# A change to a kernel

A Trainium2 kernel in raw Bass. Each change is traced through the code before it is run; then its result is given, and at the end why.

## The inputs

From the reference program:

~~~python
D_MODEL = 1024
BATCH = 1
SEQ = 256
DEPTH = 2
HEAD_DIM = 64
MIX_WIDTH = D_MODEL
A_HEADS = 4
DIFF_QK_DIM = HEAD_DIM // 2
DIFF_V_DIM = HEAD_DIM
B_HEADS = 6
C_HEADS = 6
DILATED_PATTERNS = ((128, 1), (512, 4), (2048, 16))
Q_BLOCK = 128
ROPE_THETA = 10000.0
D_FF = 2816
CONV_WIDTH = 3
NORM_EPS = 1e-6
SUBLN_EPS = 1e-5
FORGET_BIAS_INIT = 4.0
A_Q = A_HEADS * 2 * DIFF_QK_DIM
A_K = A_HEADS * 2 * DIFF_QK_DIM
A_V = A_HEADS * DIFF_V_DIM
B_W = B_HEADS * HEAD_DIM
C_W = C_HEADS * HEAD_DIM
IN_COLS = A_Q + A_K + A_V + 3 * B_W + 3 * C_W + C_HEADS
GRID_W = 64
EPS = 1e-6
NA_HEADS = 6
NA_WIN_H = 8
NA_WIN_W = 16
A_WIDTH = NA_HEADS * HEAD_DIM
MLA_HEADS = 6
MLA_Q_RANK = 256
MLA_KV_RANK = 128
MLA_NOPE = 64
MLA_ROPE = 32
MLA_QK = MLA_NOPE + MLA_ROPE
MLA_V = 64
B_WIDTH = MLA_HEADS * MLA_V
CONV_GROUPS = 4
CONV_CH = CONV_GROUPS * HEAD_DIM
CONV_W = 3
C_WIDTH = CONV_CH
D_MIX = A_WIDTH + B_WIDTH + C_WIDTH
IN_COLS_2 = sum(IN_SIZES)
N_EXPERTS = 16
EXPERT_FF = 1024
def setup_inputs(seed=0):
    out = dict(first_inputs(seed))
    for name, value in second_inputs(seed + 1).items():
        if name != "x":
            out[name + "_2"] = value
    return out
def setup_inputs(seed=0):
    import zlib
    import numpy as np
    out = dict(_drawn_inputs(seed))
    spreads = {}
    factors = {'g_attn': 3.952,
     'diff_lambda': 3.565,
     'subln_g': 5.825,
     'g_mlp': 3.276,
     'conv_b': 4.23,
     'q_norm_a_2': 3.117,
     'k_norm_a_2': 3.32,
     'cq_norm_2': 3.652,
     'q_norm_b_2': 3.806,
     'k_norm_b_2': 3.653,
     'b_router_2': 8.0}
    for name, (base, spread) in spreads.items():
        noise = np.random.default_rng([zlib.crc32(name.encode()), seed]).standard_normal(out[name].shape)
        drawn = base * np.exp(spread * noise) if base else spread * noise
        out[name] = jnp.asarray(drawn.astype(out[name].dtype))
    for name, factor in factors.items():
        out[name] = (out[name] * factor).astype(out[name].dtype)
    return out
~~~

## The kernel

This version passes the check below. Parts that the changes do not touch are left out, as marked.

~~~python
import math
import numpy as np
import concourse.bass as bass
from concourse import mybir
from contextlib import ExitStack
F32 = mybir.dt.float32
ALU = mybir.AluOpType
ACT = mybir.ActivationFunctionType
AX = mybir.AxisListType
P = 128
T = 256
NC_ = T // P
D = 1024
KD = D // P
# ... lines 15 to 25 left out
EXP, CAP, EFF = 16, 32, 1024
# ... lines 27 to 44 left out
HALVED = 3
# ... lines 46 to 96 left out
GROUPS = EXP // EG
B2_N = B2_HEAD + GROUPS * G_TILES
PAIR = 2
G_SLOTS = SLOTS + PAIR
G_PAIRS = G_SLOTS // PAIR
UNITS = KD // PAIR
GROUP_UNITS = G_TILES // PAIR
LAST_UNIT = GROUPS * GROUP_UNITS - 1
assert G_TILES % G_SLOTS == 0 and SLOTS == 6 and B2_HEAD == SLOTS + PAIR and KD % PAIR == 0
TAB = {}
def _tab():
    at = 0
    for name, n in (("E", 384), ("ones", P), ("half", 28), ("lead", 1), ("colmask", GRID), ("cosM", 64), ("sinM", 64),
                    ("iota", CAP), ("fold", EXP), ("invN", 6), ("inv64", 24), ("invC", 4), ("inv96", 24), ("invD", 2), ("eps5", 8),
# ... lines 111 to 121 left out
C2 = {"norm_mix": (0, 8), "norm_ffn": (8, 8), "out_norm": (16, 8), "cq": (24, 2), "ckv": (26, 1), "qn": (27, 1),
# ... lines 123 to 152 left out
B2_COUNT = {
# ... lines 154 to 161 left out
    "b2_taps_ready": 1, "b2_shifts_done": 1, "b2_shifts_read": 1,
    "b2_conv_ready": 1, "b2_head_flipped": MLH, "b2_head_ready": MLH,
    "b2_mixed_sumsq": 2, "b2_mixed_rstd": 2,
    "b2_mixed_ready": 1,
# ... lines 166 to 175 stand in the diff
}
NORMS1 = 2 * DEPTH
STREAM_COUNT = {
    "b1_sumsq": 4 * NORMS1, "b1_normed": 2 * NORMS1, "b1_stream_flipped": 4 * NORMS1, "b1_stream_by_act": 8 * NORMS1,
# ... lines 180 to 186 stand in the diff
}
COUNTS = {**B1_COUNT, **STREAM_COUNT, **B2_COUNT, **G_COUNT, **SHARED_COUNT}
HEAD_LOADED = ("head_or_row_loaded", "head_or_left_loaded", "head_loaded")
ONCE = ("cols_loaded", "x_loaded", "first_tab_loaded", *HEAD_LOADED, "rows_loaded", "gate_bias", "csil", "rpb_loaded",
        "rpb_copied", "router_loaded", "pads_cleared", "fin_gain", "fin_sumsq", "fin_mean", "fin_rstd", "fin_scaled", "out_stored")
MISCOUNT = []
class Count:
    def __init__(self, sems, turn, counts, step, block=0):
        self.sems, self.turn, self.counts, self.step, self.block = sems, turn, counts, step, block
        self.sent, self.last = {}, None
    def at(self, name, k):
        if self.turn is None:
            return self.sems[name], k
        per = self.counts[name]
        if name in SHARED_COUNT:
            return self.sems[name], sum(per[:self.turn + self.block]) + k
        return self.sems[name], (sum(per[:self.turn]) if isinstance(per, tuple) else self.turn * per) + k
    def up(self, name=None):
        name = name or self.step
        self.sent[name] = self.sent.get(name, 0) + 1
        self.last = (name, self.sent[name])
        return self.sems[name]
    def own(self):
        return self.at(*self.last)
# ... lines 211 to 216 left out
def two_blocks(nc, a, out):
    ctx = ExitStack()
    with ctx:
# ... lines 220 to 222 left out
        router = sb("router", [P, DEPTH * KD * EXP + EXP])
# ... lines 224 to 230 left out
        after_b1 = fixed[:, 80:80 + PAIR * EFF]
        assert NLIVE <= 80 and 80 + PAIR * EFF <= o + P + NFG + 2 * NR1
# ... lines 233 to 241 left out
        ps = [ctx.enter_context(nc.psum_tensor(f"ps{i}", [P, N], F32)) for i in range(8)]
        small = {}
        at = [0]
# ... lines 245 to 282 left out
        aff = sm_("aff", 32)
        affe = sm_("affe", 32)
        slot = sm_("slot", 32)
# ... lines 286 to 288 left out
        m8 = sm_("m8", 8)
# ... lines 290 to 296 left out
        E = tb("E")
        ident = E[:, P:2 * P]
        ones = tb("ones")
        tri = tb("tri")
        causal, mult = tb("causal"), tb("mult")
# ... lines 302 to 326 left out
        xsT = wide[:, 2048:3072].rearrange("p (k s) -> p k s", k=KD)
# ... lines 328 to 335 left out
        rsel = pT[:, 0, 0:256]
        rcum = pT[:, 0, 256:512]
# ... lines 338 to 355 left out
            seen[b1_slot(t)] += 32 if tile[1] == "up" else 16
            B1_ARR.append(seen[b1_slot(t)])
        for l in range(DEPTH):
# ... lines 359 to 362 left out
            for n in range(GROUPS * G_TILES // PAIR):
# ... lines 364 to 369 left out
        def g_loaded(L, g, j):
            if isinstance(g, int):
                n = (g * G_TILES + j) // PAIR
                return arrived[pair_slot(n)], G_ARR[L][n]
            n = (G_TILES + j) // PAIR
# ... lines 375 to 386 left out
        def pair_at(n):
            i = pair_slot(n)
            return extra[:, 0:PAIR * TILE] if i == SLOTS else ring[:, i:i + PAIR, :].rearrange("p s m -> p (s m)")
        def unit_long(n):
            q = n % GROUP_UNITS
            if q // UNITS == 2:
                return q % UNITS < UNITS // 2
            return n >= GROUP_UNITS or q >= UNITS + UNITS // 2
        def unit_whole(n):
            return n >= GROUP_UNITS and n % GROUP_UNITS < 2 * UNITS
        def unit_part(n):
            r = n % UNITS
            if unit_whole(n):
                return range(r, r + 1), range(KD)
            if unit_long(n):
                e, k = EG // 2 * (r % 2), 2 * PAIR * (r // 2)
                return range(e, e + EG // 2), range(k, k + 2 * PAIR)
            return range(EG), range(PAIR * r, PAIR * (r + 1))
        def expert_row(n, e, k):
            es, ks = unit_part(n)
            i, q = e - es[0], k - ks[0]
            if pair_slot(n) == SLOTS + 1:
                return once[i][:, q * EFF:(q + 1) * EFF]
            if n == G_PAIRS + 1 and i == EG - 1:
# ... lines 411 to 417 stand in the diff
            return cols[:, o + i:o + i + n]
        def r1(l, name):
            o, n = R1[name]
            return rows[:, l * NR1 + o:l * NR1 + o + n]
        def c2(l, name, i=0, n=1):
            o, _ = C2[name]
            o += 8 + l * NC2
            return cols[:, o + i:o + i + n]
# ... lines 426 to 473 left out
                return tile_done, b1_used(B1_AT[(1, "up", j)])
# ... lines 475 to 515 left out
        def _(sp):
# ... lines 517 to 522 left out
            def half_in(i, ks, sem):
                t = FAST + i
                src = a["w_in"][0, :, IN1_ORDER[i] * N:(IN1_ORDER[i] + 1) * N].rearrange("(k p) n -> p k n", p=P)
                sp.dma_start(slot_at(t).rearrange("p (k n) -> p k n", k=KD)[:, ks, :], src[:, ks, :]).then_inc(sem, 16)
# ... lines 527 to 546 left out
            for t, (L, kind, j) in enumerate(B1_TILES):
                if t < FAST + HALVED:
                    continue
                if (L, kind, j) == (0, "up", 4):
# ... lines 551 to 553 left out
                    sp.dma_start(router[:, 0:DEPTH * KD * EXP].rearrange("p (l k n) -> p l k n", n=EXP, k=KD),
# ... lines 555 to 587 left out
            for L in range(DEPTH):
                s = Count(sems, L, COUNTS, None, DEPTH)
                def head_tile(t):
# ... lines 591 to 593 left out
                    else:
                        sp.wait_ge(tile_done, g_used(L - 1, 0, GROUPS * G_TILES - 1 - PAIR * (3 - t // 2)))
# ... lines 596 to 614 left out
                def pair_rows(n):
                    g, q = n // GROUP_UNITS, n % GROUP_UNITS
                    w = (a["w_gate_2"], a["w_up_2"], a["w_down_2"])[q // UNITS]
                    es, ks = unit_part(n)
                    first = L * EXP + g * EG + es[0]
                    return w[first:first + len(es)].rearrange("e (p k) n -> p e k n", k=KD)[:, :, ks[0]:ks[0] + len(ks), :]
# ... lines 621 to 623 left out
                def row_part(i):
                    n = G_PAIRS + 1
                    sp.dma_start(pair_at(n).rearrange("p (e k m) -> p e k m", e=EG, k=PAIR)[:, 0:EG - 1, i, :],
# ... lines 627 to 657 left out
                sp.wait_ge(*s.at("b2_out_flipped", 5))
                sp.wait_ge(*s.at("b2_mixed_sumsq", 2))
                once_part(1)
                sp.wait_ge(tile_done, b2_used(L, 7))
# ... lines 662 to 668 stand in the diff
                    row_part(i)
                for n in range(G_PAIRS + 2, GROUPS * G_TILES // PAIR):
                    sp.wait_ge(tile_done, g_used(L, 0, PAIR * pair_before(n) + PAIR - 1))
                    if n < LAST_UNIT:
                        pair(n)
                last = pair_at(LAST_UNIT).rearrange("p (e k m) -> p k e m", e=EG, k=PAIR)
                rows_ = pair_rows(LAST_UNIT).rearrange("p e k m -> p k e m")
                sp.dma_start(last[:, 0, :, :], rows_[:, 0, :, :]).then_inc(sems["head_or_row_loaded"], 16)
                sp.dma_start(last[:, 1, :, 0:N], rows_[:, 1, :, 0:N]).then_inc(sems["head_or_left_loaded"], 16)
                sp.dma_start(last[:, 1, :, N:EFF], rows_[:, 1, :, N:EFF]).then_inc(arrived[pair_slot(LAST_UNIT)], 16)
# ... lines 679 to 685 left out
        def _(pe):
# ... lines 687 to 698 left out
            def flip(s, pre, m, blocks):
# ... lines 700 to 702 left out
                for i, (c, kc) in enumerate(blocks):
                    last = nc.tensor.transpose(ps[6 + m % 2][:, i * P:(i + 1) * P],
                                               sm[:, m % 3, i * P:(i + 1) * P], ident)
# ... lines 706 to 717 left out
            def flip_raw(L, c):
                pe.wait_ge(*x_ready(L, c, 1))
                for hf in range(2):
                    for q in range(4):
                        k = 4 * hf + q
                        last = nc.tensor.transpose(ps[4 + 2 * c + hf][:, q * P:(q + 1) * P], x[:, c, k * P:(k + 1) * P], ident)
                    last.then_inc(mix[L].up("b2_x_flipped"), 1)
            stream = Count(sems, None, COUNTS, "b1_normed")
            def flip_stream(n, c):
                pe.wait_ge(*stream.at("b1_normed", 2 * n + c + 1))
                for hf in range(2):
                    for q in range(4):
                        last = nc.tensor.transpose(ps[4 + 2 * c + hf][:, q * P:(q + 1) * P], by_chunk(4 * hf + q, c), ident)
# ... lines 731 to 734 left out
            for L in range(DEPTH):
                s = Count(sems, L, COUNTS, "dve_step")
                def modulation(q):
# ... lines 738 to 745 left out
                    if i // 2 in (2, 5):
                        last = mm(ps[b][:, :], ones, acc[:, q % 2, :], start=True, stop=True)
                    else:
                        for n in range(4):
                            last = mm(ps[b][:, n:n + 1], acc[:, q % 2, n * P:(n + 1) * P], ones[:, 0:1],
# ... lines 751 to 776 left out
                def linear1(i, j, c, ks=range(KD)):
                    w = min(N, IN1 - j * N)
                    t = B1_AT[(L, "in", j)]
                    if c == 0:
                        if ks[-1] < KD - 1 and i < HALVED:
# ... lines 782 to 787 left out
                    for k in ks:
                        last = mm(ps[bank1(i, c)][:, 0:w], h8[:, k, c * P:(c + 1) * P], wt[:, k, 0:w],
                                  start=k == 0, stop=k == KD - 1)
                    if ks[-1] < KD - 1:
# ... lines 792 to 796 left out
                def unread(n):
                    for _ in range(n):
                        mm(ps[COL_BANK[1]][:, :], ident, tab[:, 0:N], start=True, stop=True)
# ... lines 800 to 830 left out
                def qk_flip(u):
                    if u >= 2:
                        pe.wait_ge(*s.at("b1_qk_ready", u - 1))
                    for i in range(4):
# ... lines 835 to 837 left out
                        last = nc.tensor.transpose(ps[6 + u % 2][:, i * P:(i + 1) * P],
                                                   proj1[:, c, col:col + P], ident)
# ... lines 840 to 853 left out
                def score1(p):
                    if p >= 2:
                        pe.wait_ge(*s.at("att_max_ready", 2 * p - 2))
                    if PAIRS1[p][0] == "C":
                        for e in range(2):
                            hd = 2 * PAIRS1[p][1] + e
                            pick = ident[32 * e:32 * e + CH, 32 * e + hd:32 * e + hd + 1].to_broadcast([CH, P])
# ... lines 861 to 869 left out
                def flip1(p):
                    if p < AH:
                        if p >= 2:
                            pe.wait_ge(*copied1(s, p - 2, 0))
                        if p >= 1:
                            n = N if p == 1 else T
                            mm(ps[6 + p % 2][:, 0:n], ident, tab[:, 0:n], start=True, stop=True)
                        pe.wait_ge(*s.at("b1_weighted", p + 1))
                        for i in range(3):
                            last = nc.tensor.transpose(ps[6 + p % 2][:, i * P:(i + 1) * P],
                                                       pr1[:, (2 * p + 1) % 4, i * P:(i + 1) * P], ident)
# ... lines 881 to 943 left out
                if L == 0:
                    for i, j in enumerate(IN1_ORDER):
                        ks = high if i < HALVED else range(KD)
# ... lines 947 to 956 left out
                        if i == LAST_IN:
# ... lines 958 to 963 left out
                            ks = high
# ... lines 965 to 1074 left out
                def up(j, o, n):
                    wt = slot_at(B1_AT[(L, "up", j)]).rearrange("p (k n) -> p k n", k=KD)
                    for half in (1, 0):
                        for f in range(2):
                            for k in range(KD):
                                w = half * 256 + f * P
                                last = mm(ps[2 * (j % 2) + half][:, f * T + o:f * T + o + n], wt[:, k, w:w + P],
                                          h8[:, k, o:o + n], start=k == 0, stop=k == KD - 1)
                    if o + n == T:
                        last.then_inc(tile_done, 1)
# ... lines 1085 to 1171 left out
            for L in range(DEPTH):
# ... lines 1173 to 1205 left out
                for u, blocks in enumerate(((0, 1), (2,))):
                    for i, b in enumerate(blocks):
                        for c in range(2):
                            last = nc.tensor.transpose(ps[6 + u][:, i * T + c * P:i * T + (c + 1) * P],
                                                       proj2[:, c, CQ2 + b * P:CQ2 + (b + 1) * P], ident)
# ... lines 1211 to 1237 left out
                for u in range(3):
                    if u == 2:
                        pe.wait_ge(*s.at("b2_block_ready", 3))
                    for i in range(4):
                        b, c = 2 * u + i // 2, i % 2
                        last = nc.tensor.transpose(ps[6 + u % 2][:, i * P:(i + 1) * P],
                                                   proj2[:, c, b * P:(b + 1) * P], ident)
# ... lines 1245 to 1262 left out
                def head_flip(m):
# ... lines 1264 to 1270 left out
                    for i in range(4):
                        src = (qb, kb)[i // 2][:, i % 2, h * MQK:(h + 1) * MQK]
                        last = nc.tensor.transpose(ps[m % 2][0:MQK, i * P:(i + 1) * P], src, ident)
# ... lines 1274 to 1280 left out
                for m in range(MAPS2 + 1):
# ... lines 1282 to 1289 left out
                    if m == MAPS2:
# ... lines 1291 to 1293 left out
                        for i, (_, _, col) in enumerate(NEAR):
                            for c in range(2):
                                o = (i % 2) * T + c * P
                                last = nc.tensor.transpose(ps[(0, 1, 6)[i // 2]][:, o:o + P], proj2[:, c, col:col + P], ident)
# ... lines 1298 to 1304 left out
                def out2(bank, parts, c, n, some=slice(None)):
                    wt = slot2(B2_AT[("out", n)]).rearrange("p (k n) -> p k n", k=KD)
                    for k, at_, _ in parts[some]:
                        last = mm(ps[bank][:, :], h8[:, at_, c * P:(c + 1) * P], wt[:, k, :],
# ... lines 1309 to 1316 left out
                for i, (_, _, col) in enumerate(FAR):
                    for c in range(2):
                        o = ((i + 1) % 2) * T + c * P
                        last = nc.tensor.transpose(ps[6 + (i + 1) // 2][:, o:o + P], proj2[:, c, col:col + P], ident)
# ... lines 1321 to 1329 left out
                def flip_rows(c, halves=(0, 1)):
                    for hf in halves:
                        pe.wait_ge(*s.at("b2_mixer_added", 2 * c + hf + 1))
                        for q in range(4):
                            k = 4 * hf + q
                            last = nc.tensor.transpose(ps[4 - 4 * c + hf][:, q * P:(q + 1) * P], x[:, c, k * P:(k + 1) * P], ident)
                        last.then_inc(s.up("b2_x_flipped"), 1)
                def route(c, ks=range(KD)):
                    for k in ks:
                        o, w = 32 * (k % 4), (L * KD + k) * EXP
                        last = mm(ps[2][o:o + 32, c * P:(c + 1) * P], router[:, w:w + 32], h8[:, k, c * P:(c + 1) * P],
                                  start=k < 4, stop=k >= 4)
                    return last
                def logits(c):
                    pe.wait_ge(*s.at("b2_router_read", c + 1))
                    mm(ps[3][:, c * EXP:(c + 1) * EXP], rl[:, c, :], tb("fold"), start=True, stop=True)\
# ... lines 1346 to 1352 stand in the diff
                        mm(ps[bank][:, 0:cols_], ident, tab[:, 0:cols_], start=True, stop=True)
                out2(6, FAR, 1, 0, slice(0, 2))
                flip_rows(0)
                out2(6, FAR, 1, 0, slice(2, 3)).then_inc(tile_done, 1)
# ... lines 1357 to 1370 left out
                warm(7, 1, T)
                pe.wait_ge(*s.at("b2_logits_ready", 1))
                logits(1)
                flip_affinity(0)
                warm(7, 1)
# ... lines 1376 to 1402 stand in the diff
                                for j in range(4):
                                    o = 2 * P * j
                                    last = mm(ps[2 * part + e // 2][j * CAP:(j + 1) * CAP, e % 2 * 2 * P:(e % 2 + 1) * 2 * P],
                                              xsT[:, k, e * CAP:(e + 1) * CAP], expert_row(n0, e, k)[:, o:o + 2 * P],
                                              start=k == 0 and e % 2 == 0, stop=k == KD - 1 and e % 2 == 1)
                            if n0 == 0:
                                last.then_inc(tile_done, 1)
                        if n0:
                            last.then_inc(tile_done, PAIR)
                def outer(g, units):
                    for r in units:
                        q = 2 * UNITS + r
                        n0 = (g if isinstance(g, int) else 1) * GROUP_UNITS + q
                        es, ks = unit_part(n0)
                        if q >= GROUP_UNITS - 2:
                            warm(0, (2, 5)[q - GROUP_UNITS + 2])
                        pe.wait_ge(*g_loaded(L, g, PAIR * q))
                        for k in ks:
                            for n in range(2):
                                for e in es:
                                    last = mm(ps[6 + n][e * CAP:(e + 1) * CAP, :], hidT[:, e, k, :],
                                              expert_row(n0, e, k)[:, n * N:(n + 1) * N],
                                              start=k == 0, stop=k == KD - 1)
                        last.then_inc(tile_done, PAIR)
                def scatter(s, c, n):
                    mm(ps[4 - 2 * c + n][:, :], pgT[:, c, :], ysb[:, n * N:(n + 1) * N], start=True, stop=True)\
                        .then_inc(s.up("g_scatter_done"), 1)
                def group_head(g):
                    s = Count(sems, L * GROUPS + g, COUNTS, "g_dve_step")
# ... lines 1432 to 1450 stand in the diff
                        last = nc.tensor.transpose(ps[6][:, c * P:(c + 1) * P],
                                                   selG[:, c, :, :].rearrange("p e s -> p (e s)"), ident)
                    last.then_inc(s.up("g_weights_flipped"), 1)
                    inner(s, g, 0, range(1, UNITS))
                    inner(s, g, 1)
# ... lines 1456 to 1459 left out
                    outer(g, range(1, UNITS - 1))
                    return s.sent
                def group_tail(g, sent):
                    s = Count(sems, L * GROUPS + g, COUNTS, "g_dve_step")
                    s.sent = dict(sent)
                    outer(g, range(UNITS - 1, UNITS))
# ... lines 1466 to 1470 left out
                def last_tail(sent):
                    s = Count(sems, L * GROUPS + GROUPS - 1, COUNTS, "g_dve_step")
                    s.sent = dict(sent)
                    es, ks = unit_part(LAST_UNIT)
                    def last_row(k, n):
                        for e in es:
                            i = mm(ps[6 + n][e * CAP:(e + 1) * CAP, :], hidT[:, e, k, :],
# ... lines 1478 to 1480 left out
                    last_row(ks[0], 0)
                    last_row(ks[0], 1)
                    pe.wait_ge(sems["head_or_left_loaded"], 16 * (L + 2))
                    last_row(ks[1], 0).then_inc(tile_done, 1)
                    pe.wait_ge(*s.at("g_result_by_act", 1))
                    scatter(s, 0, 0)
                    pe.wait_ge(*g_loaded(L, GROUPS - 1, G_TILES - PAIR))
                    last_row(ks[1], 1).then_inc(tile_done, 1)
# ... lines 1489 to 1499 left out
        def _(act):
# ... lines 1501 to 1529 left out
            for L in range(DEPTH):
                s = Count(sems, L, COUNTS, "act_step")
# ... lines 1532 to 1674 left out
            mix = [Count(sems, l, COUNTS, "act_step", DEPTH) for l in range(DEPTH)]
# ... lines 1676 to 1683 left out
            def evac_raw(L, c):
                s = mix[L]
                act.wait_ge(*s.at("b2_x_flipped", 2 * c + 1))
                for k in range(4):
                    last = av(h8[:, k, c * P:(c + 1) * P], ps[4 + 2 * c][:, k * P:(k + 1) * P], ACT.Copy,
                              scale=gmix[:, k:k + 1] if L == 0 else c2(L, "norm_mix", k))
# ... lines 1690 to 1697 left out
            for L in range(DEPTH):
# ... lines 1699 to 1731 left out
                for u, blocks in enumerate(((0, 1), (2,))):
                    act.wait_ge(*s.at("b2_block_flipped", u + 1))
                    for i, b in enumerate(blocks):
                        av(cT[:, b, :], ps[6 + u][:, i * T:(i + 1) * T], ACT.Copy,
                           scale=c2(L, "cq", b) if b < 2 else c2(L, "ckv"))\
# ... lines 1737 to 1771 left out
                for u in range(3):
                    act.wait_ge(*s.at("b2_block_flipped", u + 3))
                    for i in range(2):
                        b = 2 * u + i
                        src = ps[6 + u % 2][:, i * T:(i + 1) * T]
                        if b < 3:
                            av(qT[:, b, :], src, ACT.Copy, scale=c2(L, "qn")).then_inc(s.up("b2_block_ready" if i else None), 1)
# ... lines 1779 to 1801 left out
                def gained(parts, bank, o, name):
                    for i, (k, at_, _) in enumerate(parts):
                        av(h8[:, at_, :], ps[bank][:, o + i * T:o + (i + 1) * T], ACT.Copy, scale=c2(L, "out_norm", k))\
# ... lines 1805 to 1832 left out
                def affinity_exp(c):
                    act.wait_ge(*s.at("b2_logits_ready", c + 1))
                    av(affe[:, c * EXP:(c + 1) * EXP], aff[:, c * EXP:(c + 1) * EXP], ACT.Exp,
# ... lines 1836 to 1844 left out
                router_copy(1)
                affinity_exp(1)
                ffn_norm(0)
                ffn_norm(1)
# ... lines 1849 to 1855 stand in the diff
                        i.then_inc(s.up("g_rows_by_act" if q == 3 else None), 1)
                    act.wait_ge(*s.at("g_weights_flipped", 1))
                    av(pgT[:, :, :], ps[6][:, 0:256].rearrange("p (c t) -> p c t", c=2), ACT.Copy)\
                        .then_inc(s.up("g_weights_ready"), 1)
# ... lines 1860 to 1869 left out
        def _(pool):
# ... lines 1871 to 1880 left out
            gp.memset(router[:, DEPTH * KD * EXP:(DEPTH * KD + 1) * EXP], 0.0).then_inc(sems["pads_cleared"], 1)
# ... lines 1882 to 1889 left out
            for L in range(DEPTH):
                s = Count(sems, L, COUNTS, "pool_step")
# ... lines 1892 to 1903 left out
                if L == 0:
                    pool.wait_ge(sems["cols_loaded"], 16)
                    pool.wait_ge(sems["router_loaded"], 16)
                    for l in range(DEPTH):
                        v = router[:, l * KD * EXP:(l + 1) * KD * EXP].rearrange("p (k n) -> p k n", k=KD)
                        gain = cols[:, NCOLS - (DEPTH - l) * KD:NCOLS - (DEPTH - l - 1) * KD]
                        gp.tensor_tensor(v, v, gain.unsqueeze(2).to_broadcast([P, KD, EXP]), ALU.mult)\
# ... lines 1911 to 1931 left out
            for L in range(DEPTH):
                s = Count(sems, L, COUNTS, "pool_step", DEPTH)
# ... lines 1934 to 1945 left out
                gp.tensor_tensor(nb, nb, cm, ALU.add).then_inc(s.up("b2_bias_ready"), 1)
# ... lines 1947 to 1976 left out
        def _(dve):
            tt, ts, stt = nc.vector.tensor_tensor, nc.vector.tensor_scalar, nc.vector.scalar_tensor_tensor
            cp = nc.vector.tensor_copy
            nc.vector.memset(ssm, 0.0).then_inc(sems["pads_cleared"], 1)
            def settle(s):
                dve.wait_ge(*s.own())
                cp(pad[:, 0:1], tb("half")[:, 0:1]).then_inc(s.up(), 1)
# ... lines 1984 to 2003 left out
            mix = [Count(sems, l, COUNTS, "dve_step", DEPTH) for l in range(DEPTH)]
# ... lines 2005 to 2009 left out
            def evac_raw(L, c):
                s = mix[L]
                dve.wait_ge(*s.at("b2_x_flipped", 2 * c + 2))
                for k in range(4, 8):
                    last = ts(h8[:, k, c * P:(c + 1) * P], ps[5 + 2 * c][:, (k - 4) * P:(k - 3) * P],
                              gmix[:, k:k + 1] if L == 0 else c2(L, "norm_mix", k), None, ALU.mult)
                last.then_inc(s.up("b2_x_by_dve"), 1)
            stream = Count(sems, None, COUNTS, "b1_normed")
            def norm_stream(n, c):
# ... lines 2019 to 2022 left out
                ts(xn[:, c, :], x[:, c, :], rsn[:, c:c + 1], 32.0, ALU.mult, ALU.mult).then_inc(stream.up("b1_normed"), 1)
            def evac_stream(n, c, base):
                dve.wait_ge(*stream.at("b1_stream_flipped", 4 * n + 2 * c + 2))
                for q in range(4, 8):
                    ts(h8[:, q, c * P:(c + 1) * P], ps[5 + 2 * c][:, (q - 4) * P:(q - 3) * P],
# ... lines 2028 to 2034 left out
            for L in range(DEPTH):
                s = Count(sems, L, COUNTS, "dve_step")
                def accumulate(q, ks=range(KD)):
# ... lines 2038 to 2044 left out
                    if ks[0] == 0:
                        ts(acc[:, q % 2, :], wt[:, 0, :], csil[:, 0:1], None, ALU.mult).then_inc(s.up(), 1)
                    for k in ks[ks[0] == 0:]:
# ... lines 2048 to 2074 left out
                def raw_copy(q):
# ... lines 2076 to 2078 left out
                    cp(acc[:, 1, :], ps[RAW_BANK[q]][:, :]).then_inc(s.up("b1_mod_raw_dve"), 1)
# ... lines 2080 to 2084 left out
                if L == 0:
                    dve.wait_ge(*stream.at("b1_stream_flipped", 4))
                    cp(h8[:, 4:8, P:T], ps[7][:, :].rearrange("p (k t) -> p k t", k=4)).then_inc(s.up("b1_raw_copied"), 1)
# ... lines 2088 to 2106 left out
                def lam_dots():
# ... lines 2108 to 2113 left out
                    ts(sgain, cc1(L, "subln"), lcur[:, 1:2], None, ALU.mult).then_inc(s.up(), 1)
# ... lines 2115 to 2164 left out
                def inverse(p, e):
# ... lines 2166 to 2169 left out
                    if n > SCALED:
                        dve.wait_ge(*s.own())
                        for c, (o, w) in enumerate(CAUSAL_KEYS):
                            v = pr1[:, m % 4, o:o + w]
                            ts(v, v, r2[:, c:c + 1], None, ALU.mult).then_inc(s.up("b1_weighted" if c else None), 1)
                def copy1(p):
# ... lines 2176 to 2179 left out
                    cp(pT1[:, m % 4, :], ps[7][:, 0:3 * P]).then_inc(s.up("b1_probsT_by_dve"), 1)
                def out1(p):
# ... lines 2182 to 2188 left out
                    else:
                        cp(h8[:, head_block(p), :], src[:, 0:T]).then_inc(s.up("att_out_read"), 1)
# ... lines 2191 to 2195 left out
                def forget_gate():
# ... lines 2197 to 2201 left out
                    ts(fa, fz, -1.0, 0.0, ALU.mult, ALU.max).then_inc(s.up(), 1)
# ... lines 2203 to 2256 left out
                if L == 0:
                    for i, j in enumerate(IN1_ORDER):
# ... lines 2259 to 2266 left out
                        cp(proj1[:, 1, j * N:j * N + w], ps[6 if i == 2 else 2 * (i % 2) + 1][:, 0:w]).then_inc(s.up("b1_proj_by_dve"), 1)
# ... lines 2268 to 2350 left out
                ts(h8[:, 0, :], ps[0][:, 0:T], sgain, None, ALU.mult).then_inc(s.up("b1_heads_by_dve"), 1)
                out1(NP1 - 1)
                def residual(bank, c, n, gate, name, i):
                    tmp = sm[:, i % 3, :]
                    tt(tmp, ps[bank][:, :], gates[:, 2 * gate + n, :], ALU.mult).then_inc(s.up(), 1)
# ... lines 2356 to 2374 left out
                    dve.wait_ge(tile_done, b1_used(B1_AT[(L, "up", j)]))
# ... lines 2376 to 2398 left out
                    dve.wait_ge(tile_done, b1_used(B1_AT[(1, "up", 1)]))
# ... lines 2400 to 2507 left out
                if L == DEPTH - 1:
                    tt(gmix, c2(0, "norm_mix", 0, 8), cols[:, NLIVE - 8:NLIVE], ALU.mult).then_inc(sems["fin_gain"], 1)
# ... lines 2510 to 2514 left out
                cp(both, down_done(1)).then_inc(s.up(), 1)
# ... lines 2516 to 2557 left out
            for L in range(DEPTH):
# ... lines 2559 to 2564 left out
                ts(kgain, tb("rows64"), c2(L, "kn"), None, ALU.mult).then_inc(s.up(), 1)
# ... lines 2566 to 2570 left out
                def latent_mean(q, scratch):
# ... lines 2572 to 2578 left out
                    ts(v, v, 1.0 / MQK, 1e-6, ALU.mult, ALU.add).then_inc(s.up("b2_latent_mean"), 1)
# ... lines 2580 to 2594 left out
                def project_read(i):
# ... lines 2596 to 2599 left out
                    ts(proj2[:, 1, o:o + w], ps[2 * (i % 2) + 1][:, 0:w], rmix[:, 1:2], None, ALU.mult)\
# ... lines 2601 to 2604 left out
                for c in range(2):
                    cp(k6(kb, c)[:, :, 64:96],
# ... lines 2607 to 2610 left out
                for hf in range(2):
                    dve.wait_ge(*s.at("b2_latent_done", hf + 3))
                    ts(qb[:, 1, hf * 288:(hf + 1) * 288], ps[5 + 2 * hf][:, 0:288], rsc[:, 2:3], None, ALU.mult)\
                        .then_inc(s.up("b2_latent_by_dve"), 1)
                project_read(2)
                for hf in range(2):
                    dve.wait_ge(*s.at("b2_latent_done", hf + 7))
                    v = ps[5 + 2 * hf][:, 0:384].rearrange("p (h n) -> p h n", h=3)
                    ts(kb[:, 1, hf * 288:(hf + 1) * 288].rearrange("p (h n) -> p h n", h=3)[:, :, 0:64],
                       v[:, :, 0:64], rsc[:, 3:4], None, ALU.mult).then_inc(s.up(), 1)
                    ts(vb[:, 1, 3 * hf:3 * hf + 3, :], v[:, :, 64:128], rsc[:, 3:4], None, ALU.mult)\
                        .then_inc(s.up("b2_latent_by_dve"), 1)
                for c in range(2):
# ... lines 2624 to 2628 left out
                    ts(v, v, 1.0 / HD, 1e-6, ALU.mult, ALU.add).then_inc(s.up("b2_head_mean"), 1)
# ... lines 2630 to 2643 left out
                dve.wait_ge(*s.at("b2_bias_ready", 1))
                def mask2(m):
# ... lines 2646 to 2654 left out
                    else:
                        ts(dst, src, mp["scale"], None, ALU.mult).then_inc(s.up(), 1)
# ... lines 2657 to 2660 left out
                def mixed_scale(parts):
                    dve.wait_ge(*s.at("b2_mixed_rstd", 1))
                    for c in range(2):
                        for q in parts:
                            o, n = MIXED[q]
                            v = proj2[:, c, o:o + n]
                            ts(v, v, rsm[0][:, 3 * c + q:3 * c + q + 1], None, ALU.mult)\
                                .then_inc(s.up("b2_mixed_ready" if (c, q) == (1, 1) else None), 1)
                def gained(parts, bank, o, name):
                    for i, (k, at_, _) in enumerate(parts):
                        ts(h8[:, at_, :], ps[bank][:, o + i * T:o + (i + 1) * T], c2(L, "out_norm", k), None, ALU.mult)\
# ... lines 2672 to 2705 left out
                def evac_rows(c):
                    dve.wait_ge(*s.at("b2_x_flipped", c + 6))
                    cp(h8[:, 4 - 4 * c:8 - 4 * c, c * P:(c + 1) * P], ps[5 - 5 * c][:, :].rearrange("p (k t) -> p k t", k=4))\
                        .then_inc(s.up("b2_x_by_dve"), 1)
                def logits_read(c):
                    v = aff[:, c * EXP:(c + 1) * EXP]
# ... lines 2712 to 2716 left out
                    stt(v, ps[3][:, c * EXP:(c + 1) * EXP], rff[:, c:c + 1], r2(L, "router"), ALU.mult, ALU.add)\
# ... lines 2718 to 2721 left out
                def affinity(c):
# ... lines 2723 to 2725 left out
                    ts(aff[:, c * EXP:(c + 1) * EXP], affe[:, c * EXP:(c + 1) * EXP], rd2[:, c:c + 1], None, ALU.mult)\
# ... lines 2727 to 2742 left out
                ffn_mean(1)
                logits_read(0)
                affinity(0)
                logits_read(1)
# ... lines 2747 to 2770 stand in the diff
                    s3 = slot.rearrange("p (c e) -> p c e", c=2)
# ... lines 2772 to 2788 stand in the diff
                        hv = hid[:, n * N:(n + 1) * N]
                        tt(hv, ps[2 + n][:, :], hv, ALU.mult).then_inc(s.up(), 1)
                        dve.wait_ge(*s.own())
                        nc.vector.transpose(hidT[:, 2 * n:2 * n + 2, :, :],
# ... lines 2793 to 2800 left out
                    cp(ysb[:, N:2 * N], ps[7][:, :]).then_inc(s.up("g_result_by_dve"), 1)
# ... lines 2802 to 2813 left out
def table():
# ... lines 2815 to 2820 left out
    put("ones", np.ones((P, P), np.float32))
# ... lines 2822 to 2849 left out
    put("iota", np.tile(np.arange(1, CAP + 1, dtype=np.float32)[None, :], (P, 1)))
# ... lines 2851 to 2856 left out
    put("fold", (p[:, None] % 32 == np.arange(EXP)[None, :]).astype(np.float32))
# ... lines 2858 to 2860 left out
def kernel(**inputs):
# ... lines 2862 to 2888 left out
    for n in ("w_gate_2", "w_up_2", "w_down_2"):
        arrays[n] = i[n].reshape(DEPTH * EXP, D, EFF)
# ... lines 2891 to 2896 left out
~~~

## The check

Each version is built for the chip and then run in the instruction-level simulator with its race detector on. The run must end, and the outputs must be finite and agree with the reference within bounds. A version can fail by a data race, a semaphore race, a deadlock, NaN or inf, wrong values, a read of memory that it has not written, or a refusal by the build. The simulator fills memory that was never written with NaN and refuses most reads of bytes that still belong to an earlier tile. The race detector takes semaphore waits and drains, with what follows from them, as order. Queue order serves between TensorE's matmuls and transposes, except in the row-tile case below; on another engine it does not order a compute instruction's write after an earlier compute instruction's read, whatever the distance. It also counts as data races, when nothing orders them, two engines on one PSUM bank and 32-partition quadrant, reads included; two matmuls from different row tiles of one tiling mode into one bank and quadrant; and two Pool instructions in which different Q7 cores both read or both write the same 16 partitions, the cores being counted from each operand's start partition. A wait on an engine's compute instruction covers its earlier compute instructions. Most reads of SBUF or PSUM bytes last written under another tensor's name are refused, padding included.

## Change 1, to the kernel above

~~~diff
--- before.py
+++ after.py
@@ -166,10 +166,10 @@
     "b2_mixer_added": 4, "b2_ffn_sumsq": 4, "b2_ffn_mean": 2, "b2_ffn_rstd": 2, "b2_ffn_normed": 2,
     "b2_router_done": 2, "b2_router_read": 2,
     "b2_logits_done": 2, "b2_logits_ready": 2, "b2_affinity_exps": 2, "b2_affinity_ready": 2,
-    "b2_affinity_flipped": 2, "b2_slots_ready": 5, "b2_slots_flipped": 1, "b2_bias_ready": 1,
+    "b2_affinity_flipped": 2, "b2_slots_ready": 6, "b2_slots_flipped": 2, "b2_bias_ready": 1,
 }
 G_COUNT = {
-    "g_dve_step": 6, "g_act_step": 3, "g_chosen": 1, "g_weighted": 1, "g_rows_done": 3, "g_rows_by_dve": 2,
+    "g_dve_step": 4, "g_act_step": 3, "g_chosen": 2, "g_weighted": 1, "g_rows_done": 4, "g_rows_by_dve": 3,
     "g_rows_by_act": 1, "g_weights_flipped": 1, "g_weights_ready": 1, "g_gate_silu": 2,
     "g_hidden_flipped": 2, "g_result_by_act": 1, "g_result_by_dve": 1,
     "g_scatter_done": 4, "g_scatter_added": 4,
@@ -180,7 +180,7 @@
     "b1_stream_by_dve": 8 * NORMS1, "b1_square_mean": 2 * NORMS1, "b1_rstd": 2 * NORMS1,
 }
 SHARED_COUNT = {
-    "dve_step": (301, 201, 91, 91), "act_step": (25, 25, 32, 32), "pool_step": (13, 13, 11, 9),
+    "dve_step": (301, 201, 86, 86), "act_step": (25, 25, 32, 32), "pool_step": (13, 13, 11, 9),
     **{"att_" + name: (n, n, MAPS2, MAPS2) for name, n in (
         ("scores_done", NP1), ("max_ready", 2 * NP1), ("probs_ready", 2 * NP1),
         ("probs_flipped", 2 * NP1 - AH), ("probsT_ready", NP1), ("values_done", NP1), ("out_read", NP1))},
@@ -411,7 +411,7 @@
                 return after_b1[:, q * EFF:(q + 1) * EFF]
             return pair_at(n)[:, (i * len(ks) + q) * EFF:(i * len(ks) + q + 1) * EFF]
         def row_bank(k):
-            return 7 if k < 2 else 4 + k // 4
+            return (7, 6, 4, 4, 5, 5, 5, 5)[k]
         def cc1(l, name, i=0, n=1):
             o, _ = C1[name]
             o += NLIVE + l * NC1
@@ -662,7 +662,7 @@
                 pair(3)
                 sp.wait_ge(*s.at("b2_router_done", 2))
                 once_part(2)
-                sp.wait_ge(*s.at("b2_slots_flipped", 1))
+                sp.wait_ge(*s.at("b2_slots_flipped", 2))
                 once_part(3)
                 for i in range(PAIR):
                     sp.wait_ge(tile_done, g_used(L, 0, i))
@@ -1346,7 +1346,7 @@
                         .then_inc(s.up("b2_logits_done"), 1)
                 def flip_affinity(c):
                     pe.wait_ge(*s.at("b2_affinity_ready", c + 1))
-                    nc.tensor.transpose(ps[4 + 2 * c][0:EXP, 0:P], aff[:, c * EXP:(c + 1) * EXP], ident)\
+                    nc.tensor.transpose(ps[4][0:EXP, c * P:(c + 1) * P], aff[:, c * EXP:(c + 1) * EXP], ident)\
                         .then_inc(s.up("b2_affinity_flipped"), 1)
                 def warm(bank, n, cols_=N):
                     for i in range(n):
@@ -1376,27 +1376,31 @@
                 warm(7, 1, P)
                 flip_affinity(1)
                 warm(7, 1)
-                for r in range(CAP // 8):
+                for r in range(CAP // 8 - 1):
                     pe.wait_ge(*s.at("b2_slots_ready", r + 1))
                     warm(7, 1)
+                def flip_slots(v, o):
+                    for c in range(2):
+                        last = nc.tensor.transpose(ps[5][:, o + c * EXP:o + (c + 1) * EXP], v[0:EXP, c * P:(c + 1) * P],
+                                                   ident[0:EXP, 0:EXP])
+                    last.then_inc(s.up("b2_slots_flipped"), 1)
                 pe.wait_ge(*s.at("b2_slots_ready", CAP // 8 + 1))
-                mm(ps[5][:, 0:1], ones, ones[:, 0:1], start=True, stop=True)
-                for c in range(2):
-                    last = nc.tensor.transpose(ps[5][:, c * EXP:(c + 1) * EXP], rcum[0:EXP, c * P:(c + 1) * P],
-                                               ident[0:EXP, 0:EXP])
-                last.then_inc(s.up("b2_slots_flipped"), 1)
-                warm(7, 1, T)
+                flip_slots(rsel, 2 * EXP)
+                warm(7, 1, P)
+                pe.wait_ge(*s.at("b2_slots_ready", CAP // 8 + 2))
+                flip_slots(rcum, 0)
+                warm(7, 1, P)
                 pe.wait_ge(*s.at("b2_ffn_normed", 2))
                 s.end()
-                def inner(s, g, part, units=range(UNITS)):
+                def inner(s, g, part, units=range(UNITS), rows_=None):
                     for r in units:
                         q = part * UNITS + r
                         n0 = (g if isinstance(g, int) else 1) * GROUP_UNITS + q
                         es, ks = unit_part(n0)
                         pe.wait_ge(*g_loaded(L, g, PAIR * q))
                         if n0 == 1:
-                            pe.wait_ge(*s.at("g_rows_by_dve", 2))
-                        for k in ks:
+                            pe.wait_ge(*s.at("g_rows_by_dve", 3))
+                        for k in ks if rows_ is None else rows_:
                             if part == 0 and k == 4:
                                 pe.wait_ge(*s.at("g_rows_by_act", 1))
                             for e in es:
@@ -1432,19 +1436,24 @@
                     def select(ks):
                         for k in ks:
                             for c in range(2):
+                                if k == 0:
+                                    pe.wait_ge(*s.at("g_chosen", c + 1))
                                 last = mm(ps[row_bank(k)][:, k % 4 * P:(k % 4 + 1) * P], xk[:, c, k, :],
                                           selP[:, c, :, :].rearrange("p e s -> p (e s)"), start=c == 0, stop=c == 1)
                         return last
-                    pe.wait_ge(*s.at("g_chosen", 1))
-                    select(range(2)).then_inc(s.up("g_rows_done"), 1)
-                    select(range(2, 4)).then_inc(s.up("g_rows_done"), 1)
+                    select(range(1)).then_inc(s.up("g_rows_done"), 1)
+                    select(range(1, 2)).then_inc(s.up("g_rows_done"), 1)
                     if isinstance(g, int):
                         pe.wait_ge(*s.at("g_rows_by_dve", 1))
-                        inner(s, g, 0, range(1))
+                        inner(s, g, 0, range(1), range(1))
+                        select(range(2, 4)).then_inc(s.up("g_rows_done"), 1)
+                        pe.wait_ge(*s.at("g_rows_by_dve", 2))
+                        inner(s, g, 0, range(1), range(1, PAIR))
                         select(range(4, 8)).then_inc(s.up("g_rows_done"), 1)
                     else:
+                        select(range(2, 4)).then_inc(s.up("g_rows_done"), 1)
                         select(range(4, 8)).then_inc(s.up("g_rows_done"), 1)
-                        pe.wait_ge(*s.at("g_rows_by_dve", 2))
+                        pe.wait_ge(*s.at("g_rows_by_dve", 3))
                         inner(s, g, 0, range(1))
                     pe.wait_ge(*s.at("g_weighted", 1))
                     for c in range(2):
@@ -1849,7 +1858,7 @@
                 s.end()
                 def group(g):
                     s = Count(sems, L * GROUPS + g, COUNTS, "g_act_step")
-                    act.wait_ge(*s.at("g_rows_done", 3))
+                    act.wait_ge(*s.at("g_rows_done", 4))
                     for q in range(4):
                         k = 4 + q
                         i = av(xsT[:, k, :], ps[5][:, q * P:(q + 1) * P], ACT.Copy, scale=c2(L, "norm_ffn", k))
@@ -2747,24 +2756,25 @@
                 affinity(1)
                 a3 = aff.rearrange("p (c e) -> p c e", c=2)
                 work, sel, cum = rscratch[0:EXP, :], rsel[0:EXP, :], rcum[0:EXP, :]
-                for c in range(2):
-                    dve.wait_ge(*s.at("b2_affinity_flipped", c + 1))
-                    cp(work[:, c * P:(c + 1) * P], ps[4 + 2 * c][0:EXP, 0:P]).then_inc(s.up(), 1)
+                dve.wait_ge(*s.at("b2_affinity_flipped", 2))
                 for r in range(CAP // 8):
+                    v = work if r else ps[4][0:EXP, 0:T]
+                    if r:
+                        settle(s)
+                    nc.vector.max(m8[0:EXP, :], v).then_inc(s.up(), 1)
                     settle(s)
-                    nc.vector.max(m8[0:EXP, :], work).then_inc(s.up(), 1)
-                    settle(s)
-                    nc.vector.match_replace(work, m8[0:EXP, :], work, -1.0).then_inc(s.up("b2_slots_ready"), 1)
+                    nc.vector.match_replace(work, m8[0:EXP, :], v, -1.0).then_inc(s.up("b2_slots_ready"), 1)
                 dve.wait_ge(*s.own())
-                ts(sel, work, 0.0, None, ALU.is_lt).then_inc(s.up(), 1)
+                ts(sel, work, 0.0, None, ALU.is_lt).then_inc(s.up("b2_slots_ready"), 1)
                 dve.wait_ge(*s.own())
                 nc.vector.tensor_tensor_scan(cum, ones[0:EXP, 0:1].to_broadcast([EXP, T]), sel, 0.0,
-                                             ALU.mult, ALU.add).then_inc(s.up(), 1)
+                                             ALU.mult, ALU.add).then_inc(s.up("b2_slots_ready"), 1)
+                dve.wait_ge(*s.at("b2_slots_flipped", 1))
+                cp(affe, ps[5][:, 2 * EXP:4 * EXP]).then_inc(s.up(), 1)
                 dve.wait_ge(*s.own())
-                tt(cum, cum, sel, ALU.mult).then_inc(s.up("b2_slots_ready"), 1)
-                dve.wait_ge(*s.at("b2_slots_flipped", 1))
-                cp(slot, ps[5][:, 0:32]).then_inc(s.up(), 1)
-                settle(s)
+                dve.wait_ge(*s.at("b2_slots_flipped", 2))
+                tt(slot, ps[5][:, 0:2 * EXP], affe, ALU.mult).then_inc(s.up(), 1)
+                dve.wait_ge(*s.own())
                 s.end()
                 def group(g):
                     s = Count(sems, L * GROUPS + g, COUNTS, "g_dve_step")
@@ -2772,17 +2782,21 @@
                     io = tb("iota").unsqueeze(1).to_broadcast([P, EG, CAP])
                     for c in range(2):
                         tt(selP[:, c, :, :], s3[:, c, slice(g * EG, g * EG + EG) if isinstance(g, int) else bass.ds(g * EG, EG)].unsqueeze(2).to_broadcast([P, EG, CAP]),
-                           io, ALU.is_equal).then_inc(s.up("g_chosen" if c else None), 1)
-                    dve.wait_ge(*s.own())
+                           io, ALU.is_equal).then_inc(s.up("g_chosen"), 1)
+                    def rows_evac(q):
+                        if q < 3:
+                            dve.wait_ge(*s.at("g_rows_done", q + 1))
+                        ts(xsT[:, q, :], ps[row_bank(q)][:, q * P:(q + 1) * P], c2(L, "norm_ffn", q), None, ALU.mult)\
+                            .then_inc(s.up("g_rows_by_dve" if q != 2 else None), 1)
+                    rows_evac(0)
+                    rows_evac(1)
+                    dve.wait_ge(*s.at("g_chosen", 2))
                     for c in range(2):
                         tt(selG[:, c, :, :], selP[:, c, :, :],
                            a3[:, c, slice(g * EG, g * EG + EG) if isinstance(g, int) else bass.ds(g * EG, EG)].unsqueeze(2).to_broadcast([P, EG, CAP]),
                            ALU.mult).then_inc(s.up("g_weighted" if c else None), 1)
-                    for q in range(4):
-                        if q % 2 == 0:
-                            dve.wait_ge(*s.at("g_rows_done", q // 2 + 1))
-                        ts(xsT[:, q, :], ps[row_bank(q)][:, q * P:(q + 1) * P], c2(L, "norm_ffn", q), None, ALU.mult)\
-                            .then_inc(s.up("g_rows_by_dve" if q % 2 else None), 1)
+                    rows_evac(2)
+                    rows_evac(3)
                     dve.wait_ge(*s.at("g_gate_silu", 2))
                     dve.wait_ge(tile_done, g_used(L, g, 2 * KD - 1))
                     for n in range(2):
~~~

### Trace

1. The hunks, in order.
 - Counts: `b2_slots_ready` 5 to 6, `b2_slots_flipped` 1 to 2, `g_dve_step` 6 to 4, `g_chosen` 1 to 2, `g_rows_done` 3 to 4, `g_rows_by_dve` 2 to 3, `dve_step` 91 to 86 in the last two blocks.
 - `row_bank`: k = 0 in bank 7, 1 in bank 6, 2 and 3 in bank 4, 4 to 7 in bank 5.
 - SP waits for `b2_slots_flipped` 2 before `once_part(3)`.
 - `flip_affinity` writes both halves into `ps[4]`, columns 0:128 and 128:256.
 - PE slot part: one dummy matmul is removed; `flip_slots` runs twice, `rsel` into `ps[5][:, 32:64]` and `rcum` into `ps[5][:, 0:32]`.
 - `inner` takes `rows_`.
 - `select` waits per half of `g_chosen`, and the selections are split.
 - ACT waits for `g_rows_done` 4.
 - DVE: the first round reads `ps[4]` directly; the masking moves to a product of two PSUM pieces, one copied through `affe`.
 - DVE group: `g_chosen` counts per half, and `rows_evac` is split around the `selG` products.

2. Do the counts add up? The old DVE slot part sent default steps: 2 copies, 8 settles, 4 maxima, `sel`, the scan, the slot copy and its settle, 18 in all. The new one sends 4 maxima, 1 + 2·3 = 7 settles, the `affe` copy and the slot product, 13 in all. The difference is 5, and 91 − 86 = 5. `b2_slots_ready` gets 4 + `sel` + scan = 6. `b2_slots_flipped` gets 2. In the group, default steps fall from 6 by the first `selP` half and one row evacuation, giving 4. `g_rows_by_dve` comes from q = 0, 1, 3, which is 3. `g_rows_done` has four sends on both branches of `isinstance(g, int)`. All agree.

3. `flip_affinity` in one bank. Can c = 1 write `ps[4]` while DVE reads c = 0? DVE now executes `dve.wait_ge(*s.at("b2_affinity_flipped", 2))` before it touches the bank, so both transposes are over. The second transpose clears has_written bits only, not data, as the Trainium skill's PSUM page states, and nothing accumulates here. Closed.

4. First selection round. `v = ps[4][0:EXP, 0:T]` is 16 × 256 fp32, 1 KiB of the bank. `max` takes one PSUM input. `match_replace(work, m8, v, -1.0)` reads SBUF `m8` and PSUM `v`, and writes all of `work`. The PSUM page's limit of one PSUM tensor input holds. For r = 1, 2, 3, `work` was written in the preceding round, and `settle` waits for that `b2_slots_ready`. `m8` is rewritten only after a wait covering its reader. PE's next write to bank 4 comes after slots_ready 6, which lies behind round 0. Closed.

5. The two slot flips. DVE in order:
 - `ts(sel, ...)` raises `b2_slots_ready` to 5.
 - DVE waits for its own step; the scan into `cum` raises it to 6.
 - `dve.wait_ge(*s.at("b2_slots_flipped", 1))`
 - `cp(affe, ps[5][:, 2 * EXP:4 * EXP])`, a read of bank 5 on 128 partitions.
 - DVE waits for its own copy, then for `b2_slots_flipped` 2, then the product reads `ps[5][:, 0:32]`.

 PE in order:
 - It waits for slots_ready 5; `flip_slots(rsel, 2 * EXP)` writes `ps[5][:, 32:64]` and raises `b2_slots_flipped` to 1.
 - `warm(7, 1, P)` touches bank 7.
 - It waits for slots_ready 6; `flip_slots(rcum, 0)` writes `ps[5][:, 0:32]` on 128 partitions.

 Is the copy of `ps[5][:, 32:64]` ordered with the second flip? PE's second flip is released by value 6, which the scan sends; the copy comes after the scan in DVE's stream. The copy is released by `b2_slots_flipped` 1, the first flip's send. No wait of PE depends on the copy: the copy's own step is only waited for by DVE. In the other direction, the copy does not wait for flipped 2; that wait stands after it. So the pair is unordered both ways.

6. Does it matter that the columns differ, 32:64 against 0:32? The PSUM page states that a TensorE write and a VectorE read on one bank and 32-partition quadrant at once raise a collision, also at disjoint columns of the bank. Each column is 4 bytes, so 64 columns take 256 bytes and all lie in the one 2 KiB bank 5. Both accesses cover partitions 0 to 127, so all four quadrants coincide. The check counts this as a data race. In time the two are near as well: the scan's completion releases the second flip, while the copy is next on DVE after the scan, with flipped 1 probably already met. `warm(7, 1, P)` is issued before the wait for 6, so it gives no separation after the scan.

7. Could another wait sit between? The printed PE lines from `flip_slots(rsel, 2 * EXP)` to `flip_slots(rcum, 0)` are contiguous in the diff, with only the wait for 6. The DVE lines are contiguous too. The finding stands for both L = 0 and L = 1.

8. Row selection, briefly. `select(range(1))` writes bank 7; DVE `rows_evac(0)` reads it after `g_rows_done` 1 while PE writes bank 6 for k = 1, a different bank. k = 2 and 3 write bank 4 and raise 3, which q = 2 waits for. The weight transposes into `ps[6]` wait for `g_weighted`, which DVE sends after `rows_evac(1)`, but does that cover completion of `rows_evac(1)`? By the check's rule a wait on an engine's compute instruction covers its earlier compute instructions, so it does. The wait that separates `select(1)` from the previous group's reader of bank 6 lies in lines left out.

9. `inner` with `rows_`. For integer g and unit 0, `unit_part(0)` gives k in 0..1. The two calls run k = 0 after `g_rows_by_dve` 1 and k = 1 after 2. `last.then_inc(tile_done, 1)` stands inside the k loop, so it still fires twice. Unit 1 waits for 3, sent by q = 3. PE's k = 0 products need only q = 0, and DVE's q = 2 needs `g_rows_done` 3, which PE sends after them, so no cycle forms.

10. `affe` reuse. ACT's exponentials and DVE's own reads through `affinity(1)` precede the copy through `aff` and `b2_affinity_flipped` 2. The `slot` product then reads one PSUM input and one SBUF input, legal on VectorE.

11. Weighing. Counts, operands and the row pipeline hold in the printed lines. The one fault met is in bank 5: the DVE copy of the flipped selection mask and PE's flip of the running count are ordered by no semaphore on any schedule, with all quadrants shared. It comes in the first mixture layer. The forecast is that the race detector stops this version on a PSUM bank conflict between the copy into `affe` and `flip_slots(rcum, 0)`.

Verdict before the run: it fails with a data race (chance of passing: 4 in 100).

### Result

The version failed with a data race.

~~~text
PsumBankConflict: PSUM bank conflict (core 0): PE WRITE(ps5) and the earlier DVE READ(ps5) both use PSUM bank 5, partitions 0-31, and nothing orders them: the earlier instruction is DVE instruction #1157 and engine PE is only synchronized with DVE instructions through #1156.
Prior Instruction I-9045 : DVE TensorCopy wait:S[b2_slots_flipped]>=1 out=[dt.float32@sc_set+546:[[768, 128], [1, 32]]] in=[dt.float32@ps5_set+32:[[512, 128], [1, 32]]]  update:S[dve_step]++1
Current Instruction I-3575 :  PE Matmult wait:S[b2_slots_ready]>=6 out=[dt.float32@ps5_set:[[512, 128], [1, 16]]] in=[dt.float32@tab_set+128:[[883, 16], [1, 16]], dt.float32@spare_set+1792:[[2816, 16], [1, 128]]] start_tensor_calc=True stop_tensor_calc=True is_transpose=True tile_size=(32, 128) tile_position=(0, 0) 
  Fil
~~~

## Trying a fix

Step 5 found this fault: DVE instruction #1157 is the copy of `ps[5][:, 32:64]` into `affe`, and PE's wait for `b2_slots_ready` 6 covers DVE only through #1156, the scan. PE's write of `ps5` is `flip_slots(rcum, 0)`. A repair must separate banks or add order; bank 4 is free by `b2_slots_ready` 5.

~~~diff
--- before.py
+++ after.py
@@ -1380,14 +1380,14 @@
                     pe.wait_ge(*s.at("b2_slots_ready", r + 1))
                     warm(7, 1)
-                def flip_slots(v, o):
+                def flip_slots(bank, v):
                     for c in range(2):
-                        last = nc.tensor.transpose(ps[5][:, o + c * EXP:o + (c + 1) * EXP], v[0:EXP, c * P:(c + 1) * P],
+                        last = nc.tensor.transpose(ps[bank][:, c * EXP:(c + 1) * EXP], v[0:EXP, c * P:(c + 1) * P],
                                                    ident[0:EXP, 0:EXP])
                     last.then_inc(s.up("b2_slots_flipped"), 1)
                 pe.wait_ge(*s.at("b2_slots_ready", CAP // 8 + 1))
-                flip_slots(rsel, 2 * EXP)
+                flip_slots(4, rsel)
                 warm(7, 1, P)
                 pe.wait_ge(*s.at("b2_slots_ready", CAP // 8 + 2))
-                flip_slots(rcum, 0)
+                flip_slots(5, rcum)
                 warm(7, 1, P)
                 pe.wait_ge(*s.at("b2_ffn_normed", 2))
@@ -2771,5 +2771,5 @@
                                              ALU.mult, ALU.add).then_inc(s.up("b2_slots_ready"), 1)
                 dve.wait_ge(*s.at("b2_slots_flipped", 1))
-                cp(affe, ps[5][:, 2 * EXP:4 * EXP]).then_inc(s.up(), 1)
+                cp(affe, ps[4][:, 0:2 * EXP]).then_inc(s.up(), 1)
                 dve.wait_ge(*s.own())
                 dve.wait_ge(*s.at("b2_slots_flipped", 2))
~~~

The mask flip in bank 4 follows every round 0 read through `b2_slots_ready` 5. Its copy may now overlap the count flip, which uses bank 5. PE writes bank 4 again in `select`, after `g_chosen`, which lies behind the copy. No count changes. The risk is a left-out reader of bank 4 on partitions 32 to 127, likely ordered already by the routing matmuls, or a second fault in bank 6. Both seem small, so a pass is likely. Chance of passing: 84 in 100.

The patched version passed the check.

The run confirms that the mask flip and its copy may use bank 4 while the count flip uses bank 5; the patched version was not run on a chip. The patch cures the fault: it adds no wait and keeps the overlap and every part of the change, giving up only the shared bank. That bank 4 is free on partitions 32 to 127 rested partly on left-out lines, as the forecast allowed, and the checker accepts it.

## Why change 1 failed

The deciding rule is in the check and on the Trainium skill's PSUM page: accesses of two engines to one bank and 32-partition quadrant must be ordered, whatever the columns. Before the change a single flip preceded the only read of its result, `cp(slot, ps[5][:, 0:32])`, which waited for that flip's `b2_slots_flipped`.

A chip would be exposed too: the PSUM page measured error 1004 and mostly wrong reads when such accesses overlap. How often they overlap here was not measured.

The trace in hindsight. The forecast was right. Step 5 decided it by setting the copy's wait beside the flip's wait, and step 6 supplied the bank-and-quadrant rule. The sentence "No wait of PE depends on the copy" in step 5 is true only up to the flip: PE's later waits for `g_chosen` follow the copy through `slot`. The recounts hold: 18 old default steps against 13 new in the slot part, 6 against 4 in the group, and 64 columns taking 256 bytes of one bank. The patched version keeps the row pipeline of steps 8 and 9, which the check accepts there. Step 8's remark on the previous group's reader of bank 6 rested on left-out lines; the pass settles that for the checker only.

To carry over. When a change splits one PSUM result into two pieces in the same bank, so that an engine reads the first while TensorE produces the second, check that the second write waits for that read or that the read waits for the second write, or give the pieces separate banks or separate 32-partition quadrants; disjoint columns do not help.
